# A change to a kernel

A Trainium2 kernel in Tile. Each change is traced through the code before it is run; then its result is given, and at the end why.

## The inputs

From the reference program:

~~~python
D_MODEL = 1024
BATCH = 1
SEQ = 1024
DEPTH = 1
GRID_W = 64
CTX_LEN = 256
DN_HEADS = 4
DN_HEAD_DIM = 128
DN_WIDTH = DN_HEADS * DN_HEAD_DIM
SHORT_CONV = 5
CHUNK = 64
POOL_GROUPS = 4
POOL_WINDOWS = (2, 4, 8, 16)
POOL_WIDTH = D_MODEL - DN_WIDTH
POOL_GROUP_DIM = POOL_WIDTH // POOL_GROUPS
MIX_WIDTH = DN_WIDTH + POOL_WIDTH
D_FF = 128 * ((8 * D_MODEL // 3 + 127) // 128)
FFN_CONV = 3
N_MOD = 6
NORM_EPS = 1e-6
Q_OFF = 0
K_OFF = DN_WIDTH
V_OFF = 2 * DN_WIDTH
Z_OFF = 3 * DN_WIDTH
GATE_OFF = 4 * DN_WIDTH
POOL_OFF = GATE_OFF + 4 * DN_HEADS
IN_COLS = POOL_OFF + POOL_WIDTH
kernel_name = 'hymba_gdn_pool_convffn_dit_block'
_drawn_inputs = setup_inputs
def setup_inputs(seed: int = 0) -> dict:
    key = jax.random.key(seed)
    ks = jax.random.split(key, 21)
    f32 = jnp.float32
    def nrm(k, shape, scale):
        return jax.random.normal(k, shape, f32) * scale
    dt = jnp.exp(jax.random.uniform(ks[13], (DEPTH, 2, DN_HEADS), f32,
                                    minval=math.log(1e-3), maxval=math.log(1e-1)))
    return {
        'x': nrm(ks[0], (BATCH, SEQ, D_MODEL), 1.0),
        'c': nrm(ks[1], (BATCH, D_MODEL), 1.0),
        'ctx': nrm(ks[2], (BATCH, CTX_LEN, D_MODEL), 1.0),
        'c_ctx': nrm(ks[3], (D_MODEL,), 1.0),
        'w_mod': nrm(ks[4], (DEPTH, D_MODEL, N_MOD * D_MODEL), 0.5 * D_MODEL ** -0.5),
        'b_mod': nrm(ks[5], (DEPTH, N_MOD * D_MODEL), 0.02),
        'g_pre_mix': 1.0 + nrm(ks[6], (DEPTH, D_MODEL), 0.05),
        'g_post_mix': 1.0 + nrm(ks[7], (DEPTH, D_MODEL), 0.05),
        'g_pre_ffn': 1.0 + nrm(ks[8], (DEPTH, D_MODEL), 0.05),
        'g_post_ffn': 1.0 + nrm(ks[9], (DEPTH, D_MODEL), 0.05),
        'w_in': nrm(ks[10], (DEPTH, D_MODEL, IN_COLS), D_MODEL ** -0.5),
        'conv_qkv': nrm(ks[11], (DEPTH, SHORT_CONV, 3 * DN_WIDTH), SHORT_CONV ** -0.5),
        'a_log': jnp.log(jax.random.uniform(ks[12], (DEPTH, 2, DN_HEADS), f32, minval=1.0, maxval=16.0)),
        'dt_bias': jnp.log(jnp.expm1(dt)),
        'o_norm': 1.0 + nrm(ks[14], (DEPTH, DN_HEAD_DIM), 0.05),
        'pool_w': nrm(ks[15], (DEPTH, POOL_GROUPS, POOL_GROUP_DIM, POOL_GROUP_DIM), POOL_GROUP_DIM ** -0.5),
        'pool_scale': 1.0 + nrm(ks[16], (DEPTH, POOL_WIDTH), 0.05),
        'w_out': nrm(ks[17], (DEPTH, MIX_WIDTH, D_MODEL), MIX_WIDTH ** -0.5),
        'w_up': nrm(ks[18], (DEPTH, D_MODEL, 2 * D_FF), D_MODEL ** -0.5),
        'conv_ffn': nrm(ks[19], (DEPTH, FFN_CONV, D_FF), FFN_CONV ** -0.5),
        'w_down': nrm(ks[20], (DEPTH, D_FF, D_MODEL), D_FF ** -0.5),
    }
def setup_inputs(seed=0):
    import zlib
    import numpy as np
    out = dict(_drawn_inputs(seed))
    spreads = {}
    factors = {'ctx': 6.143,
     'c_ctx': 8.0,
     'g_pre_mix': 3.021,
     'g_post_mix': 3.736,
     'g_pre_ffn': 3.001,
     'g_post_ffn': 3.801,
     'o_norm': 6.792,
     'pool_scale': 4.34}
    for name, (base, spread) in spreads.items():
        noise = np.random.default_rng([zlib.crc32(name.encode()), seed]).standard_normal(out[name].shape)
        drawn = base * np.exp(spread * noise) if base else spread * noise
        out[name] = jnp.asarray(drawn.astype(out[name].dtype))
    for name, factor in factors.items():
        out[name] = (out[name] * factor).astype(out[name].dtype)
    return out
~~~

## The kernel

This version passes the check below. Parts that the changes do not touch are left out, as marked.

~~~python
from contextlib import ExitStack
import numpy as np
import concourse.bass as bass
import concourse.tile as tile
from concourse import mybir
from concourse._compat import with_exitstack
F32 = mybir.dt.float32
F32R = mybir.dt.float32r
I32 = mybir.dt.int32
AF = mybir.ActivationFunctionType
ALU = mybir.AluOpType
PSUM = bass.MemoryType.PSUM
DRAM = bass.MemoryType.DRAM
P = 128
D = 1024
KT = D // P
T = 1024
NT = T // P
TC = 256
NTC = TC // P
NH = 4
NF = 22
WINDOWS = (2, 4, 8, 16)
GW = 64
GR = T // GW
EPS = 1e-6
# ... lines 27 to 36 left out
def kernel_body(ctx: ExitStack, tc: tile.TileContext, I, out):
    nc = tc.nc
    V, S, G, TE = nc.vector, nc.scalar, nc.gpsimd, nc.tensor
    const = ctx.enter_context(tc.tile_pool(name="const", bufs=1, side="left"))
    dram = ctx.enter_context(tc.tile_pool(name="dram", bufs=1, space=DRAM))
# ... lines 42 to 59 left out
        for _ in range(3):
# ... lines 61 to 65 left out
    blk_i = [dram.tile([2, 4, 8, 32, 32], F32, name=f"blk_i{h}") for h in range(5)]
    blk_x = [dram.tile([2, 4, 8, 32, 32], F32, name=f"blk_x{h}") for h in range(5)]
    blk_t = [dram.tile([2, 4, 8, 32, 32], F32, name=f"blk_t{h}") for h in range(5)]
    qkvd = [[dram.tile([P, T], F32, name=f"qkvd{h}_{i}") for i in range(3)] for h in range(NH)]
    zdram = [dram.tile([P, T], F32, name=f"zdram{h}") for h in range(NH)]
    mixh = [dram.tile([NT, P, P], F32, name=f"mixh{h}") for h in range(NH)]
    mixp = [dram.tile([NT, P, P], F32, name=f"mixp{h}") for h in range(4)]
# ... lines 73 to 77 left out
    a2 = const.tile([P, 8], F32, name="a2")
    ssq = const.tile([P, 16], F32, name="ssq")
# ... lines 80 to 91 stand in the diff
    hctx, dctx, st, st2 = ExitStack(), ExitStack(), ExitStack(), ExitStack()
    hp = hctx.enter_context(tc.tile_pool(name="hT", bufs=1, side="right", reuse_waits="tile"))
    h_hi = hp.tile([P, KT, T], F32R, name="h_hi")
    h_lo = hp.tile([P, KT, T], F32R, name="h_lo")
    wp = hctx.enter_context(tc.tile_pool(name="win", bufs=3, side="right", reuse_waits="tile"))
    da = dctx.enter_context(tc.tile_pool(name="dna", bufs=2, side="left", reuse_waits="tile"))
    cp = st.enter_context(tc.tile_pool(name="hc", bufs=1, side="left", reuse_waits="tile"))
    c_hi = cp.tile([P, KT, TC], F32R, name="c_hi")
    c_lo = cp.tile([P, KT, TC], F32R, name="c_lo")
    gsb = cp.tile([P, TC + T], F32, name="gsb")
    xp = st2.enter_context(tc.tile_pool(name="xload", bufs=1, side="left", reuse_waits="tile"))
# ... lines 103 to 105 left out
        ps = pa([P, 512])
# ... lines 107 to 116 left out
    S.dma_start(out=xc, in_=I["ctx"].rearrange("(t p) d -> p t d", p=P))
    S.dma_start(out=cst, in_=I["consts"])
    S.dma_start(out=gv, in_=I["gatevec"].partition_broadcast(P))
    S.dma_start(out=wg, in_=I["w_gate"])
# ... lines 121 to 123 left out
            w = xp.tile([P, 4, 512], F32, name="w_mod", bufs=3)
# ... lines 125 to 128 left out
    for cg in (2, 3, 0, 1):
# ... lines 130 to 138 left out
            sq = xp.tile([P, D], mybir.dt.bfloat16, name="sq")
# ... lines 140 to 165 left out
    def gate_tables(who, nt, o):
# ... lines 167 to 170 left out
        ps = pb([P, nt, 16])
# ... lines 172 to 180 left out
        S.activation(e, e, AF.Exp, scale=-1.0)
# ... lines 182 to 197 left out
        cum, eg, neg, etg, etot = tl("ncum"), tl("eg"), tl("neg"), tl("etg"), tl("etot")
# ... lines 199 to 210 left out
        gt[who] = dict(beta=beta, ncum=cum, eg=eg, neg=neg, etg=etg, etot=etot, gd=gd)
    S.activation(gv[:, 0, :], gv[:, 0, :], AF.Exp)
    V.tensor_scalar(gv[:, 0, :], gv[:, 0, :], -1.0, None, ALU.mult)
    gate_tables("c", NTC, 0)
# ... lines 215 to 221 stand in the diff
            split(whi, wlo, w)
# ... lines 223 to 254 stand in the diff
            xv = xp.tile([P, D], F32, name="xv", bufs=5)
            nc.sync.dma_start(out=xv, in_=xsrc[t])
            xt.append(xv)
        token_stats(xt[4 * hf:4 * hf + 4], 4 * hf)
        gps = pa([P, 512])
        make_hT(xt[4 * hf:4 * hf + 4], h_hi, h_lo, 512 * hf, 0, gps)
# ... lines 261 to 264 left out
    nt, ng, GT = 8, 2, 4
    dp = dctx.enter_context(tc.tile_pool(name="dn", bufs=1, side="left", reuse_waits="tile"))
    pctx = ExitStack()
    pp = pctx.enter_context(tc.tile_pool(name="dnp", bufs=1, side="right", reuse_waits="tile"))
    Ut = [dp.tile([P, 8, 64], F32, name=f"U{d}") for d in range(2)]
    for d in range(2):
        G.memset(Ut[d], 0.0)
    raws = [pp.tile([P, T + 4], F32, name=f"raw{i}") for i in range(2)]
# ... lines 273 to 275 left out
    rawc = [0]
    state = {}
    def t4(name):
        return pp.tile([P, T], F32, name=name, tag="t4", bufs=3)
    def head_tables(who, h):
        tb = gt[who]
        names = ("beta", "ncum", "eg", "neg", "etg", "etot")
        if who == "c":
            r = {n: tb[n].rearrange("p (d h) t -> p d (h t)", d=2) for n in names}
            r["gd"] = tb["gd"].rearrange("(d h) t -> d (h t)", d=2)
        else:
            r = {n: tb[n].rearrange("p (d h) t -> p d h t", d=2)[:, :, h, :] for n in names}
            r["gd"] = tb["gd"].rearrange("(d h) t -> d h t", d=2)[:, h, :]
        return r
    def dn_tok(kq, vT, tb, hasq):
        sk = dp.tile([P, 8], F32, name="sk", bufs=3)
        sq_ = dp.tile([P, 8], F32, name="sqq", bufs=3) if hasq else None
        ktok, vr = [], []
        for i in range(ng):
            ps = pb([P, GT, P])
            for t in range(GT):
                TE.transpose(ps[:, t, :], kq[:, 0, (i * GT + t) * P:(i * GT + t + 1) * P], ident)
            kt = dp.tile([P, GT, P], F32, name="ktok", bufs=4)
            S.copy(kt, ps)
            for t in range(GT):
# ... lines 301 to 306 stand in the diff
        bp = dp.tile([P, 2, 8], F32, name="bp", bufs=3)
        btg = dp.tile([P, 2, 8], F32, name="btg", bufs=3)
        V.tensor_scalar(ske, sk, EPS, None, ALU.add)
        rsqrt(sr, ske, nt)
        V.tensor_tensor(rc, sr, sr, ALU.mult)
        V.tensor_tensor(sr, sr, ske, ALU.mult)
# ... lines 313 to 326 stand in the diff
                for t in range(GT):
# ... lines 328 to 359 stand in the diff
                                           ALU.mult, ALU.mult)
                for q in range(4):
# ... lines 362 to 368 stand in the diff
        B = pp.tile([P, 32, 32], F32, name="sB")
        X = pp.tile([P, 32, 32], F32, name="sX")
        tmp = pp.tile([P, 256], F32, name="stmp")
        for d in range(2):
            nc.sync.dma_start(out=X[32 * d:32 * d + 32], in_=v[0][d])
# ... lines 374 to 385 stand in the diff
        S.copy(B[:n], X[:n].rearrange("p r c -> p c r"))
# ... lines 387 to 485 stand in the diff
        rs = dp.tile([P, 4], F32, name="ors", bufs=2)
        for i, t in enumerate(tiles):
            jk = dp.tile([P, P], mybir.dt.bfloat16, name="jk", bufs=2)
            S.activation(jk, otiles[t], AF.Square, accum_out=ss[:, i:i + 1])
# ... lines 490 to 496 stand in the diff
        for i, t in enumerate(tiles):
            z = dp.tile([P, P], F32, name="z", bufs=3)
# ... lines 499 to 573 stand in the diff
            dst = rbuf[:, 0:n] if 2 * s < w else m.rearrange("p (r c) -> p r c", c=GW)
            V.tensor_tensor(dst, rbuf[:, 0:n], rbuf[:, s:s + n], ALU.add)
            s *= 2
        for hf in range(2):
            hs = slice(512 * hf, 512 * hf + 512)
            inv = dp.tile([P, 512], F32, name="inv", tag="N", bufs=8)
# ... lines 580 to 584 left out
            split(mh, ml, m[:, hs])
            ps = pb([P, 512])
            for i, (a, b) in enumerate(((pwh, mh), (pwh, ml), (pwl, mh))):
                TE.matmul(ps, lhsT=a, rhs=b, start=(i == 0), stop=(i == 2))
            y = dp.tile([P, 4, P], F32, name="py", tag="A", bufs=4)
            S.activation(y.rearrange("p t c -> p (t c)"), ps, AF.Copy, scale=sm[:, SM_PSC + gi:SM_PSC + gi + 1])
# ... lines 591 to 604 stand in the diff
        V.tensor_tensor(ggc[:, 0], mod[:, 16:24, 0], sm[:, SM_GPOST:SM_GPOST + 8], ALU.mult)
        V.tensor_tensor(ggc[:, 1], mod[:, 40:48, 0], sm[:, SM_GPOSTF:SM_GPOSTF + 8], ALU.mult)
        gp = pb([P, P])
        TE.transpose(gp[:16, :], ggc.rearrange("p a k -> p (a k)"), ident)
        ggs = wp.tile([16, P], F32, name="ggs", tag="w_lo")
# ... lines 610 to 632 stand in the diff
    wop = wo_ctx.enter_context(tc.tile_pool(name="wo", bufs=1, side="right", reuse_waits="tile"))
    wo_hi = wop.tile([P, KT, D], F32R, name="wo_hi")
    wo_lo = wop.tile([P, KT, D], F32R, name="wo_lo")
    yp = wop.tile([P, NT, D], F32, name="yp")
# ... lines 637 to 667 stand in the diff
    h2_hi = h2p.tile([P, KT, T], F32R, name="h2_hi")
    h2_lo = h2p.tile([P, KT, T], F32R, name="h2_lo")
    wf_ctx = ExitStack()
    wf = wf_ctx.enter_context(tc.tile_pool(name="wfin", bufs=1, side="left", reuse_waits="tile"))
# ... lines 672 to 681 left out
        ps = [pa([P, 512]) for _ in range(2)]
# ... lines 683 to 687 left out
        sq = wf.tile([P, D], F32, name="ysq", bufs=1)
        ss = small.tile([P, 1], F32, name="yss")
        rs = small.tile([P, 1], F32, name="yrs")
        S.activation(sq, y, AF.Square, accum_out=ss)
# ... lines 692 to 696 left out
        S.activation(sq, y, AF.Square, accum_out=ss)
# ... lines 698 to 700 left out
        for hf in range(2):
# ... lines 702 to 711 left out
    fp = fctx.enter_context(tc.tile_pool(name="ffn", bufs=2, side="right", reuse_waits="tile"))
# ... lines 713 to 719 left out
    def split_w(src, shape, tag, bufs):
        w = fp.tile(shape, F32, name="f_st", tag="f_st", bufs=3)
        nc.sync.dma_start(out=w, in_=src)
        whi = fp.tile(shape, F32R, name=f"{tag}h", bufs=bufs)
        wlo = fp.tile(shape, F32R, name=f"{tag}l", bufs=bufs)
        split(whi, wlo, w)
        return whi, wlo
    ends = {0: 1}
    f = 1
    while f < NF:
        n = 2 if NF - f != 3 else 3
# ... lines 731 to 750 stand in the diff
        dw[f] = split_w(I["w_down"][f * P:(f + 1) * P, :], [P, D], "wd", 3)
        if f not in ends:
            continue
        fs = range(f - ends[f] + 1, f + 1)
# ... lines 755 to 761 stand in the diff
                        TE.matmul(ps[g], lhsT=a[:, ts], rhs=b[:, 512 * g:512 * g + 512],
                                  start=(ff == fs[0] and i == 0), stop=(ff == fs[-1] and i == 2))
            for g in range(2):
                av = acc[:, t, 512 * g:512 * g + 512]
                if f == 0:
                    S.copy(av, ps[g])
                else:
                    V.tensor_tensor(av, ps[g], av, ALU.add)
            if last:
                x1 = fp.tile([P, D], F32, name="x1", tag="f_st", bufs=3)
                nc.sync.dma_start(out=x1, in_=x1d[t])
                sq = fp.tile([P, D], F32, name="sqo", tag="sg", bufs=2)
# ... lines 774 to 776 left out
                V.tensor_scalar(ss, ss, 1.0 / D, EPS, ALU.mult, ALU.add)
                rsqrt(rs, ss, 1)
                V.scalar_tensor_tensor(sq, acc[:, t, :], rs, gg2, ALU.mult, ALU.mult)
                G.tensor_tensor(sq, sq, x1, ALU.add)
                nc.sync.dma_start(out=out[t * P:(t + 1) * P, :], in_=sq)
    fctx.close()
# ... lines 783 to 788 stand in the diff
    i = np.arange(P)
    c = np.zeros((P, C_N), np.float32)
    c[:, C_ID:C_ID + P] = np.eye(P)
# ... lines 792 to 797 left out
    for g, w in enumerate(WINDOWS):
        left = w // 2
# ... lines 800 to 804 left out
def _lay(inp):
# ... lines 806 to 812 left out
    w_in, w_mod = a["w_in"][0], a["w_mod"][0]
    wg = np.zeros((P, KT, 32), np.float32)
    wg[:, :, :16] = w_in[:, 2048:2064].reshape(KT, P, 16).transpose(1, 0, 2)
    consts, inv = _consts()
    return {
# ... lines 818 to 824 stand in the diff
def kernel(**inputs):
    import concourse.bacc as bacc
    from concourse.bass_utils import run_bass_kernel_spmd
# ... lines 828 to 838 left out
~~~

## The check

Each version is built for the chip and then run in the instruction-level simulator with its race detector on. The run must end, and the outputs must be finite and agree with the reference within bounds. A version can fail by a data race, a semaphore race, a deadlock, NaN or inf, wrong values, a read of memory that it has not written, or a refusal by the build. The simulator fills memory that was never written with NaN and refuses most reads of bytes that still belong to an earlier tile. Tile gives a tile its slot at its first write; tiles of one tag take their slots in the order in which the code first writes them, while other ready work may be reordered; a deadlock over slots is found when the kernel is built.

## Change 1, to the kernel above

~~~diff
--- before.py
+++ after.py
@@ -80,12 +80,15 @@
     rstd = const.tile([P, 16], F32, name="rstd")
     sh1 = mod[:, 0:8, :]
     bm = sm[:, SM_BMOD:SM_BMOD + 48]
-    psA = ctx.enter_context(tc.tile_pool(name="psA", bufs=3, space=PSUM))
-    psB = ctx.enter_context(tc.tile_pool(name="psB", bufs=5, space=PSUM))
+    psA = ctx.enter_context(tc.tile_pool(name="psA", bufs=2, space=PSUM))
+    psB = ctx.enter_context(tc.tile_pool(name="psB", bufs=2, space=PSUM))
+    psC = ctx.enter_context(tc.tile_pool(name="psC", bufs=4, space=PSUM))
     def pa(shape):
         return psA.tile(shape, F32, name="pa", tag="pa")
     def pb(shape):
         return psB.tile(shape, F32, name="pb", tag="pb")
+    def pc(shape):
+        return psC.tile(shape, F32, name="pc", tag="pc")
     def split(dst_hi, dst_lo, src):
         S.copy(dst_hi, src)
         V.tensor_tensor(dst_lo, src, dst_hi.bitcast(F32), ALU.subtract)
@@ -215,7 +218,7 @@
     def load_split(src):
         his, los = [], []
         for j in range(2):
-            w = wp.tile([P, 4, P], F32, name="w_st", bufs=2)
+            w = wp.tile([P, 4, P], F32, name="w_st", bufs=4)
             nc.sync.dma_start(out=w, in_=src[:, 4 * j:4 * j + 4])
             whi = wp.tile([P, 4, P], F32R, name="w_hi")
             wlo = wp.tile([P, 4, P], F32R, name="w_lo")
@@ -223,32 +226,38 @@
             his.append(whi)
             los.append(wlo)
         return his, los
-    def gemm_T(whi, wlo, hi, lo, n):
-        pss = [pa([P, min(512, n)]) for _ in range((n + 511) // 512)]
-        for k in range(KT):
-            for i, (a, b) in enumerate(((whi, hi), (whi, lo), (wlo, hi))):
-                for g, ps in enumerate(pss):
-                    w = ps.shape[1]
-                    TE.matmul(ps, lhsT=(a[k // 4][:, k % 4, :] if isinstance(a, list) else a[:, k, :]),
-                              rhs=b[:, k, g * 512:g * 512 + w],
-                              start=(k == 0 and i == 0), stop=(k == KT - 1 and i == 2))
-        return pss
-    def conv_silu(pss, j, dst, n, rw):
+    def gemm_T(whi, wlo, hi, lo, n, evict, pool=pa):
+        for g in range((n + 511) // 512):
+            w = min(512, n)
+            ps = pool([P, w])
+            gs = slice(g * 512, g * 512 + w)
+            for k in range(KT):
+                a = [x[k // 4][:, k % 4, :] if isinstance(x, list) else x[:, k, :] for x in (whi, wlo)]
+                TE.matmul(ps, lhsT=a[0], rhs=hi[:, k, gs], start=(k == 0), stop=False)
+                TE.matmul(ps, lhsT=a[0], rhs=lo[:, k, gs], start=False, stop=False)
+                TE.matmul(ps, lhsT=a[1], rhs=hi[:, k, gs], start=False, stop=(k == KT - 1))
+                if k % 2 == 1:
+                    yield 2.6 * w / 512
+            evict(g, gs, ps)
+    def conv_silu(j, dst, n, rw):
         cw = sm[:, SM_CONV + 5 * j:SM_CONV + 5 * j + 5]
-        for g, ps in enumerate(pss):
-            S.copy(rw[:, 2 + g * 512:2 + g * 512 + ps.shape[1]], ps)
         S.activation(dst, rw[:, 0:n], AF.Copy, scale=cw[:, 0:1])
         for m in range(1, 5):
             V.scalar_tensor_tensor(dst, rw[:, m:m + n], cw[:, m:m + 1], dst, ALU.mult, ALU.add)
         S.activation(dst, dst, AF.Silu)
+    def to_raw(rw):
+        return lambda g, gs, ps: S.copy(rw[:, 2 + gs.start:2 + gs.stop], ps)
+    def drain(gen):
+        for _ in gen:
+            pass
     kvc = da.tile([P, 2, T], F32, name="kq", tag="kq")
     rawcs = [cp.tile([P, TC + 4], F32, name=f"rawc{i}") for i in range(2)]
     for r in rawcs:
         G.memset(r[:, 0:2], 0.0)
         G.memset(r[:, TC + 2:TC + 4], 0.0)
     for n, j in enumerate(range(4, 12)):
-        pss = gemm_T(*load_split(I["w_in_t"][j]), c_hi, c_lo, TC)
-        conv_silu(pss, j, kvc[:, n // 4, (n % 4) * TC:(n % 4 + 1) * TC], TC, rawcs[n % 2])
+        drain(gemm_T(*load_split(I["w_in_t"][j]), c_hi, c_lo, TC, to_raw(rawcs[n % 2])))
+        conv_silu(j, kvc[:, n // 4, (n % 4) * TC:(n % 4 + 1) * TC], TC, rawcs[n % 2])
     xt = []
     for hf in range(2):
         for t in range(4 * hf, 4 * hf + 4):
@@ -301,6 +310,7 @@
                 jk = dp.tile([P, P], mybir.dt.bfloat16, name="jk", bufs=2)
                 S.activation(jk, kt[:, t, :], AF.Square, accum_out=sk[:, i * GT + t:i * GT + t + 1])
             ktok.append(kt)
+            yield 1.5
         ske = dp.tile([P, 8], F32, name="ske", bufs=2)
         sr = dp.tile([P, 8], F32, name="sr", bufs=2)
         rc = dp.tile([P, 8], F32, name="rc", bufs=2)
@@ -313,14 +323,18 @@
         for d in range(2):
             V.tensor_tensor(bp[:, d, :], tb["beta"][:, d, :], rc, ALU.mult)
             V.tensor_tensor(btg[:, d, :], bp[:, d, :], tb["etg"][:, d, :], ALU.mult)
+        yield 4.0
+        return dict(ktok=ktok, vr=vr, bp=bp, btg=btg, sq=sq_, sr=sr)
+    def dn_vals(kq, vT, tk, hasq):
         for i in range(ng):
             ps = pb([P, GT, P])
             for t in range(GT):
                 TE.transpose(ps[:, t, :], vT[:, (i * GT + t) * P:(i * GT + t + 1) * P], ident)
             vt = dp.tile([P, GT, P], F32, name="vr", bufs=4)
             for t in range(GT):
-                S.activation(vt[:, t, :], ps[:, t, :], AF.Copy, scale=sr[:, i * GT + t:i * GT + t + 1])
-            vr.append(vt)
+                S.activation(vt[:, t, :], ps[:, t, :], AF.Copy, scale=tk["sr"][:, i * GT + t:i * GT + t + 1])
+            tk["vr"].append(vt)
+            yield 1.5
         if hasq:
             for i in range(ng):
                 ps = pb([P, GT, P])
@@ -328,32 +342,33 @@
                     TE.transpose(ps[:, t, :], kq[:, 1, (i * GT + t) * P:(i * GT + t + 1) * P], ident)
                 for t in range(GT):
                     jk = dp.tile([P, P], mybir.dt.bfloat16, name="jk", bufs=2)
-                    S.activation(jk, ps[:, t, :], AF.Square, accum_out=sq_[:, i * GT + t:i * GT + t + 1])
-            V.tensor_scalar(sq_, sq_, P * EPS, P * EPS * EPS, ALU.mult, ALU.add)
-        return dict(ktok=ktok, vr=vr, bp=bp, btg=btg, sq=sq_)
+                    S.activation(jk, ps[:, t, :], AF.Square, accum_out=tk["sq"][:, i * GT + t:i * GT + t + 1])
+                yield 1.0
+            V.tensor_scalar(tk["sq"], tk["sq"], P * EPS, P * EPS * EPS, ALU.mult, ALU.add)
     def decay(tb, d, i):
-        Gb = pool_of_decay[0].tile([P, GT, P], F32, name="Gb", bufs=2)
+        Gb = dp.tile([P, GT, P], F32, name="Gb", bufs=2)
         nc.sync.dma_start(out=Gb, in_=tb["gd"][d, i * GT * P:(i + 1) * GT * P].partition_broadcast(P))
         for t in range(GT):
-            G.tensor_scalar(Gb[:, t, :], Gb[:, t, :], tb["ncum"][:, d, i * GT + t:i * GT + t + 1], 0.0, ALU.add, ALU.min)
+            V.tensor_scalar(Gb[:, t, :], Gb[:, t, :], tb["ncum"][:, d, i * GT + t:i * GT + t + 1], 0.0,
+                            ALU.add, ALU.min)
         S.activation(Gb, Gb, AF.Exp)
         sg = 1 if d == 0 else -1
         G.affine_select(out=Gb, in_=Gb, pattern=[[0, GT], [sg, P]], compare_op=ALU.is_ge, fill=0.0, base=0,
                         channel_multiplier=-sg)
         return Gb
-    pool_of_decay = [dp]
+    def kprod(kq, i, c):
+        ps = pb([P, GT, P])
+        for t in range(GT):
+            ts = slice((i * GT + t) * P, (i * GT + t + 1) * P)
+            TE.matmul(ps[:, t, :], lhsT=kq[:, 0, ts], rhs=kq[:, c, ts], start=True, stop=True)
+        return ps
     def dn_prep(kq, tb, tk, blk):
         Nn = {}
-        for j in range(ng):
+        for i in range(ng):
+            ps = kprod(kq, i, 0)
             for d in range(2):
-                i = j if d == 0 else ng - 1 - j
                 Dt = decay(tb, d, i)
                 N = dp.tile([P, GT, P], F32, name="N", bufs=8)
-                ps = pb([P, GT, P])
-                for t in range(GT):
-                    tt = i * GT + t
-                    TE.matmul(ps[:, t, :], lhsT=kq[:, 0, tt * P:(tt + 1) * P], rhs=kq[:, 0, tt * P:(tt + 1) * P],
-                              start=True, stop=True)
                 for t in range(GT):
                     tt = i * GT + t
                     V.scalar_tensor_tensor(N[:, t, :], ps[:, t, :], tk["bp"][:, d, tt:tt + 1], Dt[:, t, :],
@@ -362,7 +377,19 @@
                     nc.sync.dma_start(out=blk[0][d, q, i * GT:(i + 1) * GT].rearrange("u r c -> r u c"),
                                       in_=N[32 * q:32 * q + 32, :, 32 * q:32 * q + 32])
                 Nn[d, i] = N
+                yield 2.0
         return Nn
+    def dn_attn(kq, tb):
+        Aa = {}
+        for i in range(ng):
+            ps = kprod(kq, i, 1)
+            for d in range(2):
+                Dt = decay(tb, d, i)
+                A = dp.tile([P, GT, P], F32, name="A", bufs=4)
+                V.tensor_tensor(A, ps, Dt, ALU.mult)
+                Aa[d, i] = A
+                yield 2.0
+        return Aa
     def dn_solve(blk):
         n = 64
         v = [x.rearrange("d q u r c -> d (q u) r c") for x in blk]
@@ -374,12 +401,14 @@
         V.tensor_copy(B[0:32], X[0:32].rearrange("p r c -> p c r"))
         S.copy(B[32:64], X[32:64])
         V.tensor_scalar(X[:n], B[:n], -1.0, None, ALU.mult)
+        yield 8.0
         for m in range(1, 31):
             r = 31 - m
             tv = tmp[:n, :r * m].rearrange("p (r c) -> p r c", c=m)
             V.tensor_tensor(tv, bc(B[:n, m + 1:32, m:m + 1], [n, r, m]), bc(X[:n, m:m + 1, 0:m], [n, r, m]),
                             ALU.mult)
             V.tensor_tensor(X[:n, m + 1:32, 0:m], X[:n, m + 1:32, 0:m], tv, ALU.subtract)
+            yield 0.8
         G.affine_select(out=X[:n], in_=X[:n], pattern=[[1, 32], [-1, 32]], compare_op=ALU.is_gt, fill=0.0,
                         base=0, channel_multiplier=0)
         G.memset(X[:n].rearrange("p r c -> p (r c)")[:, 0:1024:33], 1.0)
@@ -387,99 +416,119 @@
         for d in range(2):
             nc.sync.dma_start(out=v[1][d], in_=X[32 * d:32 * d + 32])
             nc.sync.dma_start(out=v[2][d], in_=B[32 * d:32 * d + 32])
-    def dn_double(d, i, N, blk):
-        U = Ut[d][:, i * GT:(i + 1) * GT, :]
-        xs, ts = (blk[2], blk[1]) if d == 0 else (blk[1], blk[2])
-        for q in ((0, 1, 2) if d == 0 else (1, 2, 3)):
-            c = 32 * (q % 2)
-            nc.sync.dma_start(out=U[32 * q:32 * q + 32, :, c:c + 32],
-                              in_=ts[d, q, i * GT:(i + 1) * GT].rearrange("u r c -> r u c"))
-        for q in range(4):
-            nc.sync.dma_start(out=N[32 * q:32 * q + 32, :, 32 * q:32 * q + 32],
-                              in_=xs[d, q, i * GT:(i + 1) * GT].rearrange("u r c -> r u c"))
-        a0, b0 = (0, 32) if d == 0 else (32, 0)
+        yield 5.0
+    def dn_double(gi, Nd, blk):
+        U = [Ut[d][:, gi[d] * GT:(gi[d] + 1) * GT, :] for d in range(2)]
+        for d in range(2):
+            xs, ts = (blk[2], blk[1]) if d == 0 else (blk[1], blk[2])
+            us = slice(gi[d] * GT, (gi[d] + 1) * GT)
+            for q in ((0, 1, 2) if d == 0 else (1, 2, 3)):
+                c = 32 * (q % 2)
+                nc.sync.dma_start(out=U[d][32 * q:32 * q + 32, :, c:c + 32],
+                                  in_=ts[d, q, us].rearrange("u r c -> r u c"))
+            for q in range(4):
+                nc.sync.dma_start(out=Nd[d][32 * q:32 * q + 32, :, 32 * q:32 * q + 32],
+                                  in_=xs[d, q, us].rearrange("u r c -> r u c"))
+        yield 4.0
         W = dp.tile([P, GT, 64], F32, name="W32", tag="W", bufs=2)[:, :, 0:32]
-        wps, tps = pb([P, GT, 32]), pb([P, GT, 32])
-        ua = 0 if d == 0 else 32
-        for pr in range(2):
-            a, b = 64 * pr + a0, 64 * pr + b0
-            for t in range(GT):
-                TE.matmul(wps[b:b + 32, t, :], lhsT=N[a:a + 32, t, b:b + 32], rhs=U[a:a + 32, t, ua:ua + 32],
-                          start=True, stop=True)
-            S.activation(W[b:b + 32], wps[b:b + 32], AF.Copy, scale=-1.0)
-        up = 0 if d == 0 else 1
-        for pr in (up, 1 - up):
-            a, b = 64 * pr + a0, 64 * pr + b0
-            for t in range(GT):
-                if pr == up:
-                    TE.matmul(tps[b:b + 32, t, :], lhsT=N[b:b + 32, t, b:b + 32], rhs=W[b:b + 32, t, :],
+        wps, tps = pb([P, GT, 32]), pb([P, 2, GT, 32])
+        for d in range(2):
+            ua = 32 * d
+            for pr in range(2):
+                a, b = 64 * pr + 32 * d, 64 * pr + 32 - 32 * d
+                for t in range(GT):
+                    TE.matmul(wps[b:b + 32, t, :], lhsT=Nd[d][a:a + 32, t, b:b + 32], rhs=U[d][a:a + 32, t, ua:ua + 32],
                               start=True, stop=True)
-                TE.matmul(tps[a:a + 32, t, :], lhsT=W[b:b + 32, t, :], rhs=N[b:b + 32, t, b:b + 32],
-                          start=True, stop=True)
-            if pr == up:
-                S.copy(U[b:b + 32, :, ua:ua + 32], tps[b:b + 32])
-            V.tensor_copy(N[a:a + 32, :, b:b + 32], tps[a:a + 32])
-        a, b = (0, 64) if d == 0 else (64, 0)
+        S.activation(W, wps, AF.Copy, scale=-1.0)
+        yield 1.5
+        for d in range(2):
+            for pr in range(2):
+                a, b = 64 * pr + 32 * d, 64 * pr + 32 - 32 * d
+                for t in range(GT):
+                    if pr == d:
+                        TE.matmul(tps[b:b + 32, d, t, :], lhsT=Nd[d][b:b + 32, t, b:b + 32], rhs=W[b:b + 32, t, :],
+                                  start=True, stop=True)
+                    TE.matmul(tps[a:a + 32, d, t, :], lhsT=W[b:b + 32, t, :], rhs=Nd[d][b:b + 32, t, b:b + 32],
+                              start=True, stop=True)
+        for d in range(2):
+            for pr in range(2):
+                a, b = 64 * pr + 32 * d, 64 * pr + 32 - 32 * d
+                if pr == d:
+                    S.copy(U[d][b:b + 32, :, 32 * d:32 * d + 32], tps[b:b + 32, d])
+                V.tensor_copy(Nd[d][a:a + 32, :, b:b + 32], tps[a:a + 32, d])
+        yield 2.5
         W2 = dp.tile([P, GT, 64], F32, name="W64", tag="W", bufs=2)
         wps, tps = pb([P, GT, 64]), pb([P, GT, 64])
-        for t in range(GT):
-            TE.matmul(wps[b:b + 64, t, :], lhsT=N[a:a + 64, t, b:b + 64], rhs=U[a:a + 64, t, :], start=True, stop=True)
-        S.activation(W2[b:b + 64], wps[b:b + 64], AF.Copy, scale=-1.0)
-        for t in range(GT):
-            TE.matmul(tps[a:a + 64, t, :], lhsT=W2[b:b + 64, t, :], rhs=N[b:b + 64, t, b:b + 64], start=True, stop=True)
-        V.tensor_copy(N[a:a + 64, :, b:b + 64], tps[a:a + 64])
-    def dn_attn(kq, tb, d, i):
-        Dt = decay(tb, d, i)
-        A = dp.tile([P, GT, P], F32, name="A", bufs=4)
-        ps = pb([P, GT, P])
-        for t in range(GT):
-            tt = i * GT + t
-            TE.matmul(ps[:, t, :], lhsT=kq[:, 0, tt * P:(tt + 1) * P], rhs=kq[:, 1, tt * P:(tt + 1) * P],
-                      start=True, stop=True)
-        V.tensor_tensor(A, ps, Dt, ALU.mult)
-        return A
-    def dn_scan(h, kq, tb, hasq, tk, tt, Tm, Aa, otiles, first):
         for d in range(2):
-            t = tt[d]
+            a, b = 64 * d, 64 - 64 * d
+            for t in range(GT):
+                TE.matmul(wps[b:b + 64, t, :], lhsT=Nd[d][a:a + 64, t, b:b + 64], rhs=U[d][a:a + 64, t, :],
+                          start=True, stop=True)
+        S.activation(W2, wps, AF.Copy, scale=-1.0)
+        yield 1.5
+        for d in range(2):
+            a, b = 64 * d, 64 - 64 * d
+            for t in range(GT):
+                TE.matmul(tps[a:a + 64, t, :], lhsT=W2[b:b + 64, t, :], rhs=Nd[d][b:b + 64, t, b:b + 64],
+                          start=True, stop=True)
+        V.tensor_copy(Nd[0][0:64, :, 64:128], tps[0:64])
+        S.copy(Nd[1][64:128, :, 0:64], tps[64:128])
+        yield 1.5
+    def dn_scan(units, kq, tb, hasq, tk, Nn, Aa, otiles, first):
+        st_ = []
+        for key, d, t in units:
             i, u = t // GT, t % GT
             ts = slice(t * P, (t + 1) * P)
-            S0 = None if first else state[h, d]
+            p1 = pc([P, 2, P])
+            S0 = None if first else state[key, d]
+            if not first:
+                TE.matmul(p1[:, 0, :], lhsT=kq[:, 0, ts], rhs=S0, start=True, stop=True)
+            st_.append((key, d, t, i, u, ts, p1, S0))
+        Xs, p2s = [], []
+        for key, d, t, i, u, ts, p1, S0 in st_:
+            if first:
+                Xs.append(tk["vr"][i][:, u, :])
+            else:
+                X = dp.tile([P, P], F32, name="X", bufs=3)
+                V.scalar_tensor_tensor(X, p1[:, 0, :], tb["neg"][:, d, t:t + 1], tk["vr"][i][:, u, :],
+                                       ALU.mult, ALU.add)
+                Xs.append(X)
+        for x in st_:
+            key, d, t, i, u, ts, p1, S0 = x
+            p2 = pc([P, 3, P])
+            p2s.append(p2)
             if hasq:
-                S1 = dp.tile([P, P], F32, name=f"S{d}", bufs=2)
+                TE.matmul(p2[:, 1, :], lhsT=kq[:, 1, ts], rhs=S0, start=True, stop=True)
+        wss = []
+        for (key, d, t, i, u, ts, p1, S0), X in zip(st_, Xs):
+            TE.matmul(p1[:, 1, :], lhsT=Nn[d, i][:, u, :], rhs=X, start=True, stop=True)
+        for key, d, t, i, u, ts, p1, S0 in st_:
+            ws = dp.tile([P, P], F32, name="ws", bufs=3)
+            S.activation(ws, p1[:, 1, :], AF.Copy, scale=tk["btg"][:, d, t:t + 1])
+            wss.append(ws)
+        for (key, d, t, i, u, ts, p1, S0), ws, p2 in zip(st_, wss, p2s):
+            TE.matmul(p2[:, 0, :], lhsT=tk["ktok"][i][:, u, :], rhs=ws, start=True, stop=True)
+        for (key, d, t, i, u, ts, p1, S0), p2 in zip(st_, p2s):
+            S1 = dp.tile([P, P], F32, name=f"S{d}", bufs=2) if hasq else dp.tile([P, P], F32, name="Sc", bufs=9)
+            state[key, d] = S1
+            if first:
+                V.tensor_copy(S1, p2[:, 0, :])
             else:
-                S1 = dp.tile([P, P], F32, name="Sc", bufs=9)
-            state[h, d] = S1
-            if first:
-                X = tk["vr"][i][:, u, :]
+                V.scalar_tensor_tensor(S1, S0, tb["etot"][:, d, t:t + 1], p2[:, 0, :], ALU.mult, ALU.add)
+        if not hasq:
+            return
+        for (key, d, t, i, u, ts, p1, S0), p2 in zip(st_, p2s):
+            w = dp.tile([P, P], F32, name="wv", bufs=3)
+            S.activation(w, p1[:, 1, :], AF.Copy, scale=tk["bp"][:, d, t:t + 1])
+            TE.matmul(p2[:, 2, :], lhsT=Aa[d, i][:, u, :], rhs=w, start=True, stop=True)
+        for (key, d, t, i, u, ts, p1, S0), p2 in zip(st_, p2s):
+            eg = tb["eg"][:, d, t:t + 1]
+            if t not in otiles:
+                otiles[t] = dp.tile([P, P], F32, name="o", bufs=10)
+                S.activation(otiles[t], p2[:, 1, :], AF.Copy, scale=eg)
             else:
-                ps = pb([P, 2, P])
-                TE.matmul(ps[:, 0, :], lhsT=kq[:, 0, ts], rhs=S0, start=True, stop=True)
-                if hasq:
-                    TE.matmul(ps[:, 1, :], lhsT=kq[:, 1, ts], rhs=S0, start=True, stop=True)
-                X = dp.tile([P, P], F32, name="X", bufs=3)
-                V.scalar_tensor_tensor(X, ps[:, 0, :], tb["neg"][:, d, t:t + 1], tk["vr"][i][:, u, :],
-                                       ALU.mult, ALU.add)
-            wps = pb([P, P])
-            TE.matmul(wps, lhsT=Tm[d][:, u, :], rhs=X, start=True, stop=True)
-            ws = dp.tile([P, P], F32, name="ws", bufs=3)
-            S.activation(ws, wps, AF.Copy, scale=tk["btg"][:, d, t:t + 1])
-            dps = pb([P, 2, P])
-            TE.matmul(dps[:, 0, :], lhsT=tk["ktok"][i][:, u, :], rhs=ws, start=True, stop=True)
-            if first:
-                V.tensor_copy(S1, dps[:, 0, :])
-            else:
-                V.scalar_tensor_tensor(S1, S0, tb["etot"][:, d, t:t + 1], dps[:, 0, :], ALU.mult, ALU.add)
-            if hasq:
-                w = dp.tile([P, P], F32, name="wv", bufs=3)
-                S.activation(w, wps, AF.Copy, scale=tk["bp"][:, d, t:t + 1])
-                TE.matmul(dps[:, 1, :], lhsT=Aa[d][:, u, :], rhs=w, start=True, stop=True)
-                eg = tb["eg"][:, d, t:t + 1]
-                if t not in otiles:
-                    otiles[t] = dp.tile([P, P], F32, name="o", bufs=10)
-                    S.activation(otiles[t], ps[:, 1, :], AF.Copy, scale=eg)
-                else:
-                    V.scalar_tensor_tensor(otiles[t], ps[:, 1, :], eg, otiles[t], ALU.mult, ALU.add)
-                V.tensor_tensor(otiles[t], dps[:, 1, :], otiles[t], ALU.add)
+                V.scalar_tensor_tensor(otiles[t], p2[:, 1, :], eg, otiles[t], ALU.mult, ALU.add)
+            V.tensor_tensor(otiles[t], p2[:, 2, :], otiles[t], ALU.add)
     def dn_out(h, tiles, tk, otiles):
         n = len(tiles)
         ss = dp.tile([P, 4], F32, name="oss", bufs=2)
@@ -490,7 +539,7 @@
         for i, t in enumerate(tiles):
             V.scalar_tensor_tensor(ss[:, i:i + 1], ss[:, i:i + 1], 1.0 / P, tk["sq"][:, t:t + 1], ALU.mult, ALU.add)
         rsqrt(rs, ss, n)
-        ps = pb([P, n, P])
+        ps = pc([P, n, P])
         for i, t in enumerate(tiles):
             S.activation(otiles[t], otiles[t], AF.Copy, scale=rs[:, i:i + 1])
             TE.transpose(ps[:, i, :], otiles[t], ident)
@@ -499,75 +548,125 @@
             nc.sync.dma_start(out=z, in_=zdram[h][:, t * P:(t + 1) * P])
             V.scalar_tensor_tensor(z, ps[:, i, :], sm[:, SM_ONORM:SM_ONORM + 1], z, ALU.mult, ALU.mult)
             nc.sync.dma_start(out=mixh[h][t], in_=z)
-    def dn_prepare(kq, vT, tb, hasq, b):
-        blk = (blk_i[b], blk_x[b], blk_t[b])
-        tk = dn_tok(kq, vT, tb, hasq)
-        Nn = dn_prep(kq, tb, tk, blk)
-        dn_solve(blk)
+    ev = set()
+    def stream_ctx():
+        kq, tb = kvc[:, 0:1, :], head_tables("c", 0)
+        blk = (blk_i[4], blk_x[4], blk_t[4])
+        tk = yield from dn_tok(kq, kvc[:, 1, :], tb, False)
+        Nn = yield from dn_prep(kq, tb, tk, blk)
+        yield from dn_vals(kq, kvc[:, 1, :], tk, False)
+        yield from dn_solve(blk)
         for j in range(ng):
-            for d in range(2):
-                i = j if d == 0 else ng - 1 - j
-                dn_double(d, i, Nn[d, i], blk)
-        return tk, Nn
-    def dn_head(h, kq, tb, tk, Nn):
-        ot = {}
-        for j in range(2):
-            Tm = [Nn[0, j], Nn[1, 1 - j]]
-            Aa = [dn_attn(kq, tb, 0, j), dn_attn(kq, tb, 1, 1 - j)]
-            for s in range(4 * j, 4 * j + 4):
-                dn_scan(h, kq, tb, True, tk, (s, nt - 1 - s), Tm, Aa, ot, False)
+            yield from dn_double((j, j), (Nn[0, j], Nn[1, j]), blk)
+        for hp in range(2):
+            for s in range(2):
+                units = [(hh, d, 2 * hh + (s if d == 0 else 1 - s)) for hh in (2 * hp, 2 * hp + 1) for d in range(2)]
+                for u in (units[:2], units[2:]):
+                    dn_scan(u, kvc, tb, False, tk, Nn, None, None, s == 0)
+                    yield 1.5
+        ev.add("Qc")
+    heads = {}
+    def stream_P():
+        yield from stream_ctx()
+        for h in range(NH):
+            yield f"G{h}"
+            kq = da.tile([P, 2, T], F32, name="kq", tag="kq")
+            vT = t4("vT")
+            nc.sync.dma_start(out=kq[:, 0, :], in_=qkvd[h][0])
+            nc.sync.dma_start(out=vT, in_=qkvd[h][2])
+            nc.sync.dma_start(out=kq[:, 1, :], in_=qkvd[h][1])
+            yield 4.0
+            tb = head_tables("x", h)
+            blk = (blk_i[h], blk_x[h], blk_t[h])
+            tk = yield from dn_tok(kq, vT, tb, True)
+            Nn = yield from dn_prep(kq, tb, tk, blk)
+            yield from dn_vals(kq, vT, tk, True)
+            yield from dn_solve(blk)
+            heads[h] = [kq, tb, tk, Nn]
+            for j in range(ng):
+                yield from dn_double((j, 1 - j), (Nn[0, j], Nn[1, 1 - j]), blk)
+                ev.add(f"P{h}{j}")
+    def stream_Q(hs):
+        for h in hs:
+            yield f"P{h}0"
+            kq, tb, tk, Nn = heads[h]
+            Aa = yield from dn_attn(kq, tb)
+            ot = {}
+            for s in range(8):
+                if s == 4:
+                    yield f"P{h}1"
+                dn_scan([(h, 0, s), (h, 1, 7 - s)], kq, tb, True, tk, Nn, Aa, ot, False)
+                yield 2.6
                 if s == 5:
                     dn_out(h, (3, 4, 2, 5), tk, ot)
-        dn_out(h, (1, 6, 0, 7), tk, ot)
-    def gemm_head(h):
-        for c, j in ((0, 4 + h), (2, 8 + h), (1, h)):
-            pss = gemm_T(*load_split(I["w_in_t"][j]), h_hi, h_lo, T)
-            dst = t4("cv")
-            conv_silu(pss, j, dst, T, raws[rawc[0] % 2])
-            rawc[0] += 1
-            nc.sync.dma_start(out=qkvd[h][c], in_=dst)
-        pss = gemm_T(*load_split(I["w_in_t"][12 + h]), h_hi, h_lo, T)
-        zt = t4("zt")
-        for g, ps in enumerate(pss):
-            S.activation(zt[:, 512 * g:512 * g + 512], ps, AF.Silu)
-        nc.sync.dma_start(out=zdram[h], in_=zt)
-    def prepare_head(h):
-        kq = da.tile([P, 2, T], F32, name="kq", tag="kq")
-        vT = t4("vT")
-        nc.sync.dma_start(out=kq[:, 0, :], in_=qkvd[h][0])
-        nc.sync.dma_start(out=vT, in_=qkvd[h][2])
-        nc.sync.dma_start(out=kq[:, 1, :], in_=qkvd[h][1])
-        tb = head_tables("x", h)
-        tk, Nn = dn_prepare(kq, vT, tb, True, h)
-        return h, kq, tb, tk, Nn
+                    yield 1.0
+            dn_out(h, (1, 6, 0, 7), tk, ot)
+            yield 1.0
+            ev.add(f"Q{h}")
+    def gemm_cols(h, what):
+        for c in what:
+            j = {0: 4, 2: 8, 1: 0, 3: 12}[c] + h
+            w = load_split(I["w_in_t"][j])
+            if c < 3:
+                rw = raws[rawc[0] % 2]
+                rawc[0] += 1
+                yield from gemm_T(*w, h_hi, h_lo, T, to_raw(rw))
+                dst = t4("cv")
+                conv_silu(j, dst, T, rw)
+                nc.sync.dma_start(out=qkvd[h][c], in_=dst)
+            else:
+                zt = t4("zt")
+                yield from gemm_T(*w, h_hi, h_lo, T, lambda g, gs, ps: S.activation(zt[:, gs], ps, AF.Silu))
+                nc.sync.dma_start(out=zdram[h], in_=zt)
+    def run_streams(gens):
+        now = {g: 0.0 for g in gens}
+        wait = {}
+        while now:
+            ready = [g for g in now if wait.get(g) is None or wait[g] in ev]
+            g = min(ready, key=lambda x: now[x])
+            if wait.get(g):
+                wait[g] = None
+                now[g] = max(now[g], clock[0])
+            try:
+                r = next(g)
+            except StopIteration:
+                del now[g]
+                continue
+            if isinstance(r, str):
+                wait[g] = r
+            else:
+                now[g] += r
+            clock[0] = max(clock[0], min(now.values()))
+    clock = [0.0]
     def pool_group(gi):
         w = WINDOWS[gi]
-        pw = dp.tile([P, P], F32, name="pw", tag="jk2", bufs=1)
-        pwh = dp.tile([P, P], F32R, name="pwh")
-        pwl = dp.tile([P, P], F32R, name="pwl")
+        pw = dp.tile([P, P], F32, name="pw", tag="X", bufs=3)
+        pwh = dp.tile([P, P], F32R, name="pwh", tag="X", bufs=3)
+        pwl = dp.tile([P, P], F32R, name="pwl", tag="X", bufs=3)
         nc.sync.dma_start(out=pw, in_=I["pool_w"][gi])
         split(pwh, pwl, pw)
         left, wd = w // 2, GW + w - 1
         hr = GR + w - 1
-        pss = gemm_T(*load_split(I["w_in_t"][16 + gi]), h_hi, h_lo, T)
+        w_ = load_split(I["w_in_t"][16 + gi])
         u, m = t4("u"), t4("m")
         rbuf = da.tile([P, hr, GW], F32, name="rbuf", tag="kq")
         G.memset(rbuf[:, 0:left], 0.0)
         if hr - left - GR:
             G.memset(rbuf[:, left + GR:hr], 0.0)
-        for hf in range(2):
-            S.copy(u[:, 512 * hf:512 * hf + 512], pss[hf])
+        def cols(hf, gs, ps):
+            S.copy(u[:, gs], ps)
             cbuf = dp.tile([P, GR // 2, wd], F32, name="cbuf", tag="A", bufs=4)
             G.memset(cbuf[:, :, 0:left], 0.0)
             if w - 1 - left:
                 G.memset(cbuf[:, :, left + GW:wd], 0.0)
-            S.copy(cbuf[:, :, left:left + GW], pss[hf].rearrange("p (r c) -> p r c", c=GW))
+            S.copy(cbuf[:, :, left:left + GW], ps.rearrange("p (r c) -> p r c", c=GW))
             s, n = 1, wd
             while s < w:
                 n -= s
                 dst = cbuf[:, :, 0:n] if 2 * s < w else rbuf[:, left + 8 * hf:left + 8 * hf + 8]
                 V.tensor_tensor(dst, cbuf[:, :, 0:n], cbuf[:, :, s:s + n], ALU.add)
                 s *= 2
+        yield from gemm_T(*w_, h_hi, h_lo, T, cols)
         s, n = 1, hr
         while s < w:
             n -= s
@@ -591,14 +690,15 @@
             nc.sync.dma_start(out=mixp[gi][4 * hf:4 * hf + 4].rearrange("t p c -> p t c"), in_=y)
     def mod_rest():
         def load(cg, k):
-            w = wp.tile([P, 512], F32, name="w_m2", tag="w_st", bufs=2)
-            nc.sync.dma_start(out=w, in_=I["wmod2"][k * P:(k + 1) * P, cg * 512:(cg + 1) * 512])
+            w = wp.tile([P, 512], F32, name="w_m2", tag="w_st", bufs=4)
+            nc.sync.dma_start(out=w, in_=I["wmod2"][cg, :, k, :])
             return w
         m2 = wp.tile([P, 32, 2], F32, name="m2", bufs=1)
         for cg in range(8):
             mp = pb([P, 4, 2])
             mod_cols(cg, load, mp, wp, "w_hi")
             V.tensor_copy(m2[:, 4 * cg:4 * cg + 4, :], mp)
+            yield 5.0
         V.tensor_tensor(mod[:, 16:48, 0], m2[:, :, 0], bm[:, 16:48], ALU.add)
         V.scalar_tensor_tensor(a2, mod[:, 32:40, 0], 1.0, sm[:, SM_GPREF:SM_GPREF + 8], ALU.add, ALU.mult)
         ggc = wp.tile([P, 2, 8], F32, name="ggc", bufs=1)
@@ -610,23 +710,23 @@
         S.copy(ggs, gp[:16, :])
         nc.sync.dma_start(out=ggd.rearrange("a k p -> (a k) p"), in_=ggs)
     sh2 = mod[:, 24:32, 0]
-    tbc = head_tables("c", 0)
-    tkc, Nc = dn_prepare(kvc[:, 0:1, :], kvc[:, 1, :], tbc, False, 4)
-    for gi in range(4):
-        pool_group(gi)
-    heads = []
-    for h in range(NH):
-        gemm_head(h)
-        if h == 1:
-            mod_rest()
-        heads.append(prepare_head(h))
-        if h == 0:
-            for s in range(2):
-                for hh in range(NH):
-                    Tm = [Nc[0, hh // 2], Nc[1, hh // 2]]
-                    dn_scan(hh, kvc, tbc, False, tkc, (2 * hh + s, 2 * hh + 1 - s), Tm, None, None, s == 0)
-        else:
-            dn_head(*heads[h - 1])
+    def stream_G():
+        for gi in range(4):
+            yield from pool_group(gi)
+        yield from gemm_cols(0, (0, 2, 1))
+        ev.add("G0")
+        yield from gemm_cols(1, (0, 2, 1))
+        ev.add("G1")
+        yield from gemm_cols(0, (3,))
+        yield from gemm_cols(2, (0, 2, 1))
+        ev.add("G2")
+        yield from gemm_cols(1, (3,))
+        yield from gemm_cols(3, (0, 2, 1))
+        ev.add("G3")
+        yield from gemm_cols(2, (3,))
+        yield from mod_rest()
+        yield from gemm_cols(3, (3,))
+    run_streams([stream_G(), stream_P(), stream_Q((0, 1, 2))])
     pctx.close()
     hctx.close()
     wo_ctx = ExitStack()
@@ -637,31 +737,33 @@
     wst = wo_ctx.enter_context(tc.tile_pool(name="wost", bufs=1, side="right", reuse_waits="tile"))
     order = (3, 4, 2, 5, 1, 6, 0, 7)
     ks = (4, 5, 6, 7, 0, 1, 2, 3)
-    for k in ks:
-        for g in range(2):
-            gs = slice(512 * g, 512 * g + 512)
-            w = wst.tile([P, 512], F32, name="wo_st", bufs=2)
-            nc.sync.dma_start(out=w, in_=I["w_out"][k * P:(k + 1) * P, gs])
-            split(wo_hi[:, k, gs], wo_lo[:, k, gs], w)
     def wo_mm(ps, k, a, b, first, last):
         for i, (x, y) in enumerate(((a, wo_hi), (b, wo_hi), (a, wo_lo))):
             for g in range(2):
                 TE.matmul(ps[g], lhsT=x, rhs=y[:, k, 512 * g:512 * g + 512], start=(first and i == 0),
                           stop=(last and i == 2))
-    for t in order:
-        mx = wst.tile([P, 7, P], F32, name="mx", bufs=1)
-        for n, k in enumerate(ks[:7]):
-            src = mixp[k - 4] if k >= 4 else mixh[k]
-            nc.sync.dma_start(out=mx[:, n, :], in_=src[t])
-        mxh = wst.tile([P, 7, P], F32R, name="mxh", bufs=1)
-        mxl = wst.tile([P, 7, P], F32R, name="mxl", bufs=1)
-        split(mxh, mxl, mx)
-        ps = [pa([P, 512]) for _ in range(2)]
-        for n, k in enumerate(ks[:7]):
-            wo_mm(ps, k, mxh[:, n, :], mxl[:, n, :], n == 0, n == 6)
-        for g in range(2):
-            S.copy(yp[:, t, 512 * g:512 * g + 512], ps[g])
-    dn_head(*heads[3])
+    def stream_wo():
+        for k in ks:
+            for g in range(2):
+                gs = slice(512 * g, 512 * g + 512)
+                w = wst.tile([P, 512], F32, name="wo_st", bufs=2)
+                nc.sync.dma_start(out=w, in_=I["w_out"][k * P:(k + 1) * P, gs])
+                split(wo_hi[:, k, gs], wo_lo[:, k, gs], w)
+        for t in order:
+            mx = wst.tile([P, 7, P], F32, name="mx", bufs=1)
+            for n, k in enumerate(ks[:7]):
+                src = mixp[k - 4] if k >= 4 else mixh[k]
+                nc.sync.dma_start(out=mx[:, n, :], in_=src[t])
+            mxh = wst.tile([P, 7, P], F32R, name="mxh", bufs=1)
+            mxl = wst.tile([P, 7, P], F32R, name="mxl", bufs=1)
+            split(mxh, mxl, mx)
+            ps = [pa([P, 512]) for _ in range(2)]
+            for n, k in enumerate(ks[:7]):
+                wo_mm(ps, k, mxh[:, n, :], mxl[:, n, :], n == 0, n == 6)
+                yield 2.0
+            for g in range(2):
+                S.copy(yp[:, t, 512 * g:512 * g + 512], ps[g])
+    run_streams([stream_wo(), stream_Q((3,))])
     dctx.close()
     fctx = ExitStack()
     h2p = fctx.enter_context(tc.tile_pool(name="h2", bufs=1, side="left", reuse_waits="tile"))
@@ -731,20 +833,23 @@
         ends[f + n - 1] = n
         f += n
     gh, gl, dw = {}, {}, {}
+    fu = pc
+    nfd = [0]
+    def fd(shape):
+        nfd[0] += 1
+        return (pa if nfd[0] % 2 else pb)(shape)
     for f in range(NF):
-        pss = gemm_T(*split_w(I["w_up_t"][f], [P, KT, P], "wu", 3), h2_hi, h2_lo, T)
         rw = graw[f % 2]
-        for g, ps in enumerate(pss):
-            S.copy(rw[:, 1 + 512 * g:513 + 512 * g], ps)
+        drain(gemm_T(*split_w(I["w_up_t"][f], [P, KT, P], "wu", 3), h2_hi, h2_lo, T,
+                     lambda g, gs, ps: S.copy(rw[:, 1 + gs.start:1 + gs.stop], ps), fu))
         cw = sm[:, SM_FCONV + 3 * f:SM_FCONV + 3 * f + 3]
         sg = fp.tile([P, T], F32, name="sg", bufs=2)
         V.tensor_scalar(sg, rw[:, 0:T], cw[:, 0:1], None, ALU.mult)
         V.scalar_tensor_tensor(sg, rw[:, 1:T + 1], cw[:, 1:2], sg, ALU.mult, ALU.add)
         V.scalar_tensor_tensor(sg, rw[:, 2:T + 2], cw[:, 2:3], sg, ALU.mult, ALU.add)
         S.activation(sg, sg, AF.Silu)
-        pss = gemm_T(*split_w(I["w_up_t"][NF + f], [P, KT, P], "wu", 3), h2_hi, h2_lo, T)
-        for g, ps in enumerate(pss):
-            V.tensor_tensor(sg[:, 512 * g:512 * g + 512], ps, sg[:, 512 * g:512 * g + 512], ALU.mult)
+        drain(gemm_T(*split_w(I["w_up_t"][NF + f], [P, KT, P], "wu", 3), h2_hi, h2_lo, T,
+                     lambda g, gs, ps: V.tensor_tensor(sg[:, gs], ps, sg[:, gs], ALU.mult), fu))
         gh[f] = fp.tile([P, T], F32R, name="gh", bufs=3)
         gl[f] = fp.tile([P, T], F32R, name="gl", bufs=3)
         split(gh[f], gl[f], sg)
@@ -755,7 +860,7 @@
         last = f == NF - 1
         for t in range(NT):
             ts = slice(t * P, (t + 1) * P)
-            ps = [pb([P, 512]) for _ in range(2)]
+            ps = [fd([P, 512]) for _ in range(2)]
             for ff in fs:
                 for i, (a, b) in enumerate(((gh[ff], dw[ff][0]), (gh[ff], dw[ff][1]), (gl[ff], dw[ff][0]))):
                     for g in range(2):
@@ -783,6 +888,8 @@
 def _tiles(w):
     n = w.shape[1] // P
     return np.ascontiguousarray(w.reshape(w.shape[0] // P, P, n, P).transpose(2, 1, 0, 3))
+def _rows(w):
+    return np.ascontiguousarray(w.reshape(w.shape[0] // P, P, -1, 512).transpose(2, 1, 0, 3))
 def _cols(v):
     return np.ascontiguousarray(v.reshape(-1, P).T)
 def _consts():
@@ -818,7 +925,7 @@
         "x": a["x"][0], "ctx": a["ctx"][0], "smalls": np.ascontiguousarray(smalls), "consts": consts,
         "invcount": inv,
         "gatevec": np.ascontiguousarray(np.stack([a["a_log"][0].reshape(8), a["dt_bias"][0].reshape(8)])),
-        "wmod1": w_mod[:, :2048].reshape(KT, P, 4, 512).transpose(2, 1, 0, 3), "wmod2": np.ascontiguousarray(w_mod[:, 2048:]),
+        "wmod1": _rows(w_mod[:, :2048]), "wmod2": _rows(w_mod[:, 2048:]),
         "w_in_t": np.concatenate([_tiles(w_in[:, :2048]), _tiles(w_in[:, 2064:])]), "w_gate": wg,
         "pool_w": a["pool_w"][0], "w_out": a["w_out"][0], "w_up_t": _tiles(a["w_up"][0]), "w_down": a["w_down"][0],
     }
~~~

### Trace

**Step 1. Hunks.**
- PSUM pools: psA 3→2, psB 5→2, new psC 4, 8 banks in all.
- `w_st` bufs 2→4.
- `gemm_T` becomes a generator with `evict`; `conv_silu`, `to_raw` and `drain` change with it.
- `dn_tok` is split into `dn_tok` and `dn_vals`. `decay` moves to V. `kprod` is shared by both directions in `dn_prep` and `dn_attn`.
- `dn_solve` yields. `dn_double` does both directions at once. `dn_scan` works on units, with p1/p2 in psC. `dn_out` uses `pc`.
- New streams P, Q and G are merged by `run_streams` with `ev`, `wait`, `now` and `clock`.
- `pw/pwh/pwl` move to tag X. `wmod2` is relaid by `_rows`. `stream_wo` and the FFN pool choice (`fu`, `fd`) are new.

**Step 2. PSUM and psC.** 2+2+4 = 8 banks. A two-unit `dn_scan` writes p1, p1, p2, p2, which is four slots. p2 is [P,3,P], 1536 B, within 2048. The next p1 waits for the `wv` or `ws` read of the old one, which needs no further pc tile. `dn_out` takes one pc tile after earlier readers. No cycle.

**Step 3. `dn_double` coverage.** Does `S.activation(W, wps, ...)` read unwritten quadrants? d=0 writes b = 32 and 96; d=1 writes b = 0 and 64. All four quadrants are covered. tps: d=0 writes rows 32:64, 0:32 and 64:96; d=1 writes 64:96, 32:64 and 96:128. The copies read exactly those at index d. The 64-wide stage writes 64:128 (d=0) and 0:64 (d=1), so it is complete. Values match the old formulas.

**Step 4. Row tiles in one bank.** The old code had a PSUM read between row tiles. Now rows 32 (d=0) and 0 (d=1) both write quadrant 1 of tps, and rows 96 and 64 both write quadrant 2, with only queue order between them. The Trainium skill's PSUM page says writes from different row tiles into one bank and quadrant collide when simultaneous. Four matmuls of another row tile stand between each pair, but no wait or explicit drain. This stays as a lesser risk.

**Step 5. Slot tags shared by streams.** Tag X: pwh and pwl are held across a pool group's gemm, leaving one slot. The context scan's X1 is freed by its own matmul before X2 needs the slot. Tag t4: zt or u/m plus vT is at most three. Tag kq: kvc in one slot and rbufs in the other; kq0 comes after G0. N: 8 slots for two heads. None of these forms a loop.

**Step 6. Space.** `w_st` adds 4096 B and the pw tags give back 1536 B. The const pool is partly left out, so the total cannot be formed.

**Step 7. Cross-stream data through DRAM.** Which reads are protected by an event? `qkvd[h]` is read by P after `yield f"G{h}"`. `zdram[h]` is read in `dn_out` by Q, which waits only for `P{h}0` and `P{h}1`. `zdram[0]` is written in `gemm_cols(0, (3,))`, which G runs after `ev.add("G1")`. No event names it, so trace order rests entirely on the simulated clock.

**Step 8. G's times.** `gemm_T` at T=1024 yields 4×2.6 per g over two g, 20.8 per call. Four pool groups give 83.2. Three columns of head 0 give 145.6, where G0 is added. G1 comes at 208.0. `zdram[0]` is stored at about 228.8.

**Step 9. P and Q with an ideal clock.** The context stream: tok 7, prep 8, vals 3, solve 8+24+5 = 37, doubles 22, scans 12, total 89. If P resumed at 145.6, P00 would land at 217.6 and Q's first `dn_out` near 241, after 228.8. That would be safe.

**Step 10. The real clock.** `clock[0] = max(clock[0], min(now.values()))` takes the minimum over all streams, waiting ones included. Q's first `next` returns "P00", so its `now` stays 0.0. Hence min(now.values()) is 0 and `clock[0]` remains 0.0. Step 9's resume time is therefore wrong: when G0 appears, `now[g] = max(now[g], clock[0])` gives P max(89, 0) = 89, not 145.6.

**Step 11. Rerun.** P resumes at 89 with G near 148, so P runs alone until it catches up. Head 0: load 4, tok 7, prep 8, vals 3+2, solve 37, double 11, so P00 is added at 89+72 = 161, with G about 161. Q wakes at max(0, 0) = 0 and is the minimum, so it runs at once: `dn_attn` 8, four scans 10.4, now 18.4, then waits on P01. P's second double ends at 172 and adds P01, then P waits on G1. Q wakes at about 18.4 and again runs ahead of everyone: s=4, s=5, then `dn_out(0, (3, 4, 2, 5), ...)`.

**Step 12. State at that call.** G stands near 172–174, inside `gemm_cols(1, (0, 2, 1))`, before 208. The store `nc.sync.dma_start(out=zdram[h], in_=zt)` for head 0 has not been traced. `dn_out` issues `nc.sync.dma_start(out=z, in_=zdram[h][:, t * P:(t + 1) * P])` for t = 3, 4, 2, 5. Tile draws dependencies from accesses already traced, so no write precedes this read. The margin is over 50 units, so rounding does not change it. The second `dn_out(0, (1, 6, 0, 7), ...)` follows at once in Q, also too early.

**Step 13. Remaining places.** `zdram` is a fresh DRAM tile written only in `gemm_cols`. `wmod2[cg, :, k, :]` matches `_rows` with shape (8, P, KT, 512). The second `run_streams` has P30 and P31 in `ev`; `stream_wo` starts at 0 and reads mixh[0..2], which were traced earlier. FFN: fd alternates pa and pb, two slots each; harmless.

**Step 14. Weighing.** The early read of `zdram[0]` is fixed by trace order and is met on every schedule. The row-tile pair of step 4 is weighed as the lesser risk, and space is unknown. The forecast is a read of DRAM that was never written, with NaN in the mix output as the consequence if the read itself were let through.

Verdict before the run: it reads memory that it has not written, or goes out of bounds (chance of passing: 5 in 100).

### Result

The version produced NaN or inf.

~~~text
NonfiniteError: zdram0_96 has 16384 nan elements, 100%
~~~

## Why change 1 failed

Another version passed the same check. Against the failing version:

~~~diff
--- before.py
+++ after.py
@@ -431,7 +431,7 @@
                                   in_=xs[d, q, us].rearrange("u r c -> r u c"))
         yield 4.0
         W = dp.tile([P, GT, 64], F32, name="W32", tag="W", bufs=2)[:, :, 0:32]
-        wps, tps = pb([P, GT, 32]), pb([P, 2, GT, 32])
+        wps = pb([P, GT, 32])
         for d in range(2):
             ua = 32 * d
             for pr in range(2):
@@ -442,20 +442,20 @@
         S.activation(W, wps, AF.Copy, scale=-1.0)
         yield 1.5
         for d in range(2):
-            for pr in range(2):
+            tps = pb([P, GT, 32])
+            for pr in (d, 1 - d):
                 a, b = 64 * pr + 32 * d, 64 * pr + 32 - 32 * d
                 for t in range(GT):
                     if pr == d:
-                        TE.matmul(tps[b:b + 32, d, t, :], lhsT=Nd[d][b:b + 32, t, b:b + 32], rhs=W[b:b + 32, t, :],
+                        TE.matmul(tps[b:b + 32, t, :], lhsT=Nd[d][b:b + 32, t, b:b + 32], rhs=W[b:b + 32, t, :],
                                   start=True, stop=True)
-                    TE.matmul(tps[a:a + 32, d, t, :], lhsT=W[b:b + 32, t, :], rhs=Nd[d][b:b + 32, t, b:b + 32],
+                    TE.matmul(tps[a:a + 32, t, :], lhsT=W[b:b + 32, t, :], rhs=Nd[d][b:b + 32, t, b:b + 32],
                               start=True, stop=True)
-        for d in range(2):
-            for pr in range(2):
+            for pr in (d, 1 - d):
                 a, b = 64 * pr + 32 * d, 64 * pr + 32 - 32 * d
                 if pr == d:
-                    S.copy(U[d][b:b + 32, :, 32 * d:32 * d + 32], tps[b:b + 32, d])
-                V.tensor_copy(Nd[d][a:a + 32, :, b:b + 32], tps[a:a + 32, d])
+                    S.copy(U[d][b:b + 32, :, 32 * d:32 * d + 32], tps[b:b + 32])
+                V.tensor_copy(Nd[d][a:a + 32, :, b:b + 32], tps[a:a + 32])
         yield 2.5
         W2 = dp.tile([P, GT, 64], F32, name="W64", tag="W", bufs=2)
         wps, tps = pb([P, GT, 64]), pb([P, GT, 64])
@@ -598,6 +598,7 @@
                 dn_scan([(h, 0, s), (h, 1, 7 - s)], kq, tb, True, tk, Nn, Aa, ot, False)
                 yield 2.6
                 if s == 5:
+                    yield f"Z{h}"
                     dn_out(h, (3, 4, 2, 5), tk, ot)
                     yield 1.0
             dn_out(h, (1, 6, 0, 7), tk, ot)
@@ -618,6 +619,7 @@
                 zt = t4("zt")
                 yield from gemm_T(*w, h_hi, h_lo, T, lambda g, gs, ps: S.activation(zt[:, gs], ps, AF.Silu))
                 nc.sync.dma_start(out=zdram[h], in_=zt)
+                ev.add(f"Z{h}")
     def run_streams(gens):
         now = {g: 0.0 for g in gens}
         wait = {}
~~~

`dn_out` loads `z` from `zdram[h]`, but stream Q waits only for `P{h}0` and `P{h}1`. The only writer is `nc.sync.dma_start(out=zdram[h], in_=zt)` in stream G, and for head 0 it is traced after `ev.add("G1")`, at G time 228.8.

`clock[0] = max(clock[0], min(now.values()))` counts waiting streams, so Q's 0.0 holds the clock at 0. P therefore resumes at 89, not 145.6. It adds `P00` at 161 and `P01` at 172, and Q runs at once to `dn_out(0, (3, 4, 2, 5), tk, ot)` while G stands at 174.2. Tile, by the code's trace order, has no earlier write to wait for. The load of one [128, 128] slice is the message's 16384 elements, all NaN.

The repair adds `yield f"Z{h}"` before the first `dn_out` and `ev.add(f"Z{h}")` after the store. The read is then traced after its writer and depends on it, which is a cure. The rule comes from the code and the message.

The kernel before the change was protected because `gemm_head(h)` stored `zdram[h]` one turn of the loop before `dn_head(*heads[h - 1])` read that head's tile (for head 3, before `dn_head(*heads[3])` after the loop). On a chip (not run) the load would take old DRAM bytes as the gate, so results would be wrong there too.

The trace in hindsight. The forecast was right: the cause and place are the ones reported, though the run reports it as NaN. Steps 10 to 12 decided it. Recounted: 20.8 per call, 83.2, 145.6, 208.0, 228.8, 89, 161 and 172 all hold.

Step 5 is false in "X1 is freed by its own matmul before X2 needs the slot": `dn_scan` writes both X tiles before the first `Nn` matmul, so the second write waits for that matmul. There is still no loop.

The row-tile overlap of step 4 stays unsettled by the message. The passing version no longer has two row tiles writing one quadrant of `tps`. Step 6 rested on left-out lines.

To carry over. When straight-line tracing is split into streams merged by a simulated clock, check that every DRAM read whose writer is in another stream of the same `run_streams` call has an event naming its writer, and run the clock with a waiting stream's time included.
